# A change to a kernel

A Trainium2 kernel in raw Bass. Each change is traced through the code before it is run; then its result is given, and at the end why.

## The inputs

From the reference program:

~~~python
D_MODEL = 1024
BATCH = 1
SEQ = 512
DEPTH = 1
RET_HEADS = D_MODEL // 256
RET_QK_DIM = D_MODEL
RET_V_DIM = 2 * D_MODEL
RET_HEAD_QK = RET_QK_DIM // RET_HEADS
RET_HEAD_V = RET_V_DIM // RET_HEADS
RET_CHUNK = 128
ROPE_BASE = 10000.0
GN_EPS = 1e-5
CONV_DIM = D_MODEL
CONV_WIDTH = 31
LN_EPS = 1e-5
RMS_EPS = 1e-6
IN_SPLITS = (RET_QK_DIM, RET_QK_DIM, RET_V_DIM, RET_V_DIM, CONV_DIM, CONV_DIM, CONV_DIM, D_MODEL, D_MODEL)
IN_WIDTH = sum(IN_SPLITS)
MEM_LEN = 256
EPS = 1e-6
HEAD_DIM = 64
ATTN_WIDTH = D_MODEL // 2
ATTN_Q_HEADS = ATTN_WIDTH // HEAD_DIM
ATTN_KV_HEADS = 2
ATTN_REP = ATTN_Q_HEADS // ATTN_KV_HEADS
KV_WIDTH = ATTN_KV_HEADS * HEAD_DIM
WINDOW = 128
ATTN_BLOCK = 128
SGU_WIDTH = D_MODEL - ATTN_WIDTH
SGU_GROUP_DIM = 64
SGU_GROUPS = SGU_WIDTH // SGU_GROUP_DIM
SGU_CHUNK = 128
IN_WIDTH_2 = ATTN_WIDTH + 2 * KV_WIDTH + 2 * SGU_WIDTH
X_HEADS = 4
X_HEAD_DIM = D_MODEL // X_HEADS
N_GROUPS = 4
EXPERTS_PER_GROUP = 8
TOP_K = 2
MOE_BLOCK = 256
def setup_inputs(seed=0):
    out = dict(first_inputs(seed))
    for name, value in second_inputs(seed + 1).items():
        if name != "x":
            out[name + "_2"] = value
    return out
def setup_inputs(seed=0):
    import zlib
    import numpy as np
    out = dict(_drawn_inputs(seed))
    spreads = {}
    factors = {'conv_b': 4.25,
     'conv_ln_g': 4.19,
     'conv_ln_b': 8.0,
     'post_norm_g': 3.744,
     'q_norm_2': 2.953,
     'attn_sinks_2': 4.419,
     'sgu_norm_2': 4.14,
     'out_norm_sgu_2': 2.86,
     'norm_cross_2': 6.414,
     'norm_mem_2': 5.247,
     'cq_norm_2': 5.503,
     'ck_norm_2': 5.935,
     'norm_ffn_2': 8.0}
    for name, (base, spread) in spreads.items():
        noise = np.random.default_rng([zlib.crc32(name.encode()), seed]).standard_normal(out[name].shape)
        drawn = base * np.exp(spread * noise) if base else spread * noise
        out[name] = __import__('jax').numpy.asarray(drawn.astype(out[name].dtype))
    for name, factor in factors.items():
        out[name] = (out[name] * factor).astype(out[name].dtype)
    return out
~~~

## The kernel

This version passes the check below. Parts that the changes do not touch are left out, as marked.

~~~python
from contextlib import ExitStack
import concourse.bass as bass
import numpy as np
from concourse import mybir
P = 128
S = 512
D = 1024
MT = S // P
KT = D // P
HEADS, HQK, HV = 4, 256, 512
TAPS = 31
WIN_COLS = (1024, 1024, 2048, 2048, 1024, 1024, 1024, 1024, 1024)
# ... lines 13 to 22 left out
NEG = -1e30
# ... lines 24 to 33 left out
def const_table():
# ... lines 35 to 38 left out
    first = np.where(np.arange(2 * P)[None, :] >= P, band, NEG)
    parts = [
        ("ident", np.eye(P)),
        ("before", (p[:, None] < p[None, :])),
        ("causalT", (p[:, None] <= p[None, :])),
        ("ones", np.ones((P, P))),
# ... lines 45 to 53 left out
        ("first", first),
# ... lines 55 to 57 left out
    for name, a in parts:
        CONSTS[name] = (at, at + a.shape[1])
        at += a.shape[1]
    return np.concatenate([np.asarray(a, np.float32) for _, a in parts], axis=1)
# ... lines 62 to 67 left out
class Stage:
# ... lines 69 to 72 left out
    def place(self, k):
        return self.places[k]
    def before(self, k, i=0):
        b = self.places[k]
        return i * self.per[b] + (self.base[b] + self.places[:k].count(b))
def stages(n, plan):
    base, out = [0] * n, {}
    for name, uses, steps in plan:
        out[name] = st = Stage(base, uses)
        base = [b + steps * p for b, p in zip(base, st.per)]
# ... lines 83 to 85 left out
        self.eng, self.sem, self.base, self.count = eng, sem, 0, 0
# ... lines 87 to 89 left out
    def wait(self, but=0):
        self.eng.wait_ge(self.sem, self.base + (self.count - but))
# ... lines 92 to 97 left out
def from_bank(first, uses):
    return [(first + k) % 8 for k in range(uses)]
GROUP_A, GROUP_B = (1, 2, 5, 6), (0, 3, 4, 7)
CONV_BANKS, TAP_BANKS = (1, 2, 3, 5, 6, 0), (4, 7)
def head_groups(h):
    return (GROUP_A, GROUP_B) if h % 2 else (GROUP_B, GROUP_A)
def head_banks(h):
    first, second = head_groups(h)
    ln = [("ln", (0, 3), 1)] if h == 0 else []
    qk = [(f"hq{h + 1}", first, 1)] if h < HEADS - 1 else []
    return [(f"hv{h}", first, 1), *ln, (f"hz{h}", second, 1), (f"hs{h}", first, 1), (f"ho{h}", second, 1), *qk,
            (f"ht{h}", second, 1)]
MEMORY = (("xv", 0), ("xk", 0), ("xk", 1), ("xv_rest", 0))
def attention_banks(n):
# ... lines 112 to 118 stand in the diff
    ("h2T", KT, 1), ("in2", 16, 1), ("qkT", (0, 1, 2, 3, 0), 1), ("memT", (1, 2, 3, 0), 1), ("attn0", 4, 1), ("sguw", (4, 5), 1),
    ("sgu", (4, 5, 2, 3), 1), *[(f"mem{j}", (6, 7), 1) for j in range(4)], *[stage for n in range(MT) for stage in attention_banks(n)],
    ("mixT", KT, 1), ("out2", 8, 1),
    ("xkT", 4, 1), ("hqT", from_bank(4, KT), 1), ("xq", from_bank(5, 8), 1), ("xqT", (5, 6, 7, 0, 5, 6, 7, 0), 1),
# ... lines 123 to 126 left out
CHUNK_PLAN = [
    ("ada", 4, 1), ("conv", [(k + 1) % 3 for k in range(3 * KT)], 1), ("hq0", (1,), 1), *[(f"head{h}", (2, 0, 1), 1) for h in range(HEADS - 1)],
    (f"head{HEADS - 1}", (2, 0), 1),
    ("mix", (1, 2, 0), 1), ("gate", (1, 2), 1), ("mix_rest", (0, 1, 2), 1), ("out", 2, 1), ("in2", (2, 0, 1, 0), 1),
# ... lines 131 to 134 left out
def dense_pieces():
    first, chunk_of, ends = {}, [], {}
    def stage(name, per_chunk, last):
        first[name] = len(chunk_of)
        for j, n in enumerate(per_chunk):
            use = ("mix_rest", j - 3) if name == "mix" and j >= 3 else (name, j)
            chunk_of.extend((*use, k, k == n - 1) for k in range(n))
        ends.update({first[name] + p: fill for p, fill in last.items()})
    stage("conv", (2, 2, 1) * KT, {n: ("conv", n) for n in range(5 * KT)})
    stage("hq0", (4,), {3: ("hq0", 3)})
# ... lines 145 to 154 left out
    for name in ("out2", "xq", "xout"):
        stage(name, (4, 4), {3: (name, 3), 7: (name, 7)})
    used = [sum(1 for p in range(g % 4, g + 1, 4) if p not in ends) for g in range(len(chunk_of))]
# ... lines 158 to 163 stand in the diff
BLOCK2_COLS = 5
def build(nc, a, out):
    banks, chunks = stages(8, BANK_PLAN), stages(3, CHUNK_PLAN)
    ctx = ExitStack()
    with ctx:
        def sb(name, shape, dt=F32):
            return ctx.enter_context(nc.sbuf_tensor(name, shape, dt))
        def sem(name):
            return ctx.enter_context(nc.semaphore(name))
        ring = sb("ring", [P, 3, 4096])
# ... lines 174 to 180 left out
        parts = sb("parts", [P, 4, 2, 1024], F32R)
        fifth_part = act_parts[:, 2048:4096].rearrange("p (h n) -> p h n", h=2)
        def piece_parts(n):
            return parts[:, (n - 2) % 5] if (n - 2) % 5 < 4 else fifth_part
        small = sb("small", [P, 512])
        arena = sb("arena", [P, ARENA])
        def cst(name, parts=P):
            lo, hi = CONSTS[name]
            return const[0:parts, lo:hi]
        ident = cst("ident")
# ... lines 191 to 215 left out
        h0 = carve([MT, D])
        x0T = carve([KT, S])
        ada_sum = carve([8, S])
# ... lines 219 to 262 left out
        sgu_w = ring[:, 2, 0:8 * P].rearrange("p (g n) -> p g n", g=8)
        sgu_wT = ring[:, 2, 8 * P:16 * P].rearrange("p (g n) -> p g n", g=8)
# ... lines 265 to 269 left out
        memT = ring[:, 2, MM * D:MM * D + KT * MEM].rearrange("p (t n) -> p t n", t=KT)
        xv_tok = ring[:, 2, 0:MM * D].rearrange("p (m d) -> p m d", m=MM)
# ... lines 272 to 314 left out
        even_w = [carve([4096], at=0), ring[:, 1, :], ring[:, 2, :]]
        odd_w = [carve([4096], at=ARENA - MT * D), ring[:, 0, :], carve([4096], at=ARENA - 2 * MT * D)]
# ... lines 317 to 329 left out
        bank_filled = [sem(f"bank{b}_filled") for b in range(8)]
        bank_drained = [sem(f"bank{b}_drained") for b in range(8)]
        weights_landed = [sem(f"weights{s}_landed") for s in range(3)]
        weights_used = [sem(f"weights{s}_used") for s in range(3)]
        const_in, cols_in, x_in, c_in, pos_in, rows_in = (sem(n) for n in (
            "const_in", "cols_in", "x_in", "c_in", "pos_in", "rows_in"))
        ada_ready, mod_ready, h0_ready = sem("ada_sums_ready"), sem("mod_ready"), sem("h0_ready")
# ... lines 337 to 343 left out
        dense_hi = sem("dense_hi_ready")
        ln_std_ready, ln_y_ready, ln_s_ready, gated_conv_ready = (sem(n) for n in (
            "ln_std_ready", "ln_y_ready", "ln_s_ready", "gated_conv_ready"))
        decay_in, decay_used = sem("decay_in"), sem("decay_used")
        qk_ready, v_ready, z_ready = (sem(n) for n in ("qk_ready", "v_ready", "z_ready"))
        decayed_ready, var_ready, std_ready, ret_ready, retT_ready = (sem(n) for n in (
# ... lines 350 to 356 stand in the diff
            "rows_ready", "in2_ready", "qk2_ready", "qkT_ready"))
        smax_ready, p_ready, pT_ready = (sem(n) for n in ("smax_ready", "p_ready", "pT_ready"))
        sguw_in, sguwT_ready, vc_ready, actT_ready = (sem(n) for n in (
            "sguw_in", "sguwT_ready", "vc_ready", "actT_ready"))
# ... lines 361 to 372 left out
        half_landed = [sem(f"expert_half{n}_landed") for n in range(6)]
        piece_hi = sem("piece_hi_ready")
        piece_split = [sem(f"piece{n}_split") for n in range(12)]
        piece_used = [sem(f"parts{n}_used") for n in range(4)]
        up_used, down_used, up_low_ready = sem("up_pieces_used"), sem("down_pieces_used"), sem("up_low_rows_ready")
        xg_rows_ready, w1_half_used = sem("xg_rows_ready"), sem("w1_half_used")
# ... lines 379 to 386 stand in the diff
        gn_r = mini(132, 4)
        mx, nmx, den = mini(136, 32), mini(168, 32), mini(200, 32)
        eps = mini(240, 3)
# ... lines 390 to 398 left out
        c_col = mini(480, 8)
        e_one = mini(488, 4)
        mod_shift, mod_scale = mini(492, 8), mini(500, 8)
# ... lines 402 to 411 left out
        w_ada = a["w_ada"][0].rearrange("(p t) n -> p t n", t=KT)
        def piece_released(eng, g):
            if g in PIECE_FILLS:
                stage, k = PIECE_FILLS[g]
                eng.wait_ge(bank_filled[banks[stage].place(k)], banks[stage].before(k) + 1)
# ... lines 417 to 420 left out
        def _(sp):
            def chunk(stage, j, halves, i=0):
                st = chunks[stage]
                s, n = st.place(j), st.before(j, i)
                if not (isinstance(n, int) and n == 0):
                    sp.wait_ge(weights_used[s], n)
                for dst, src in halves(ring[:, s, :]):
                    sp.dma_start(dst, src).then_inc(weights_landed[s], 16)
            def pair(r, src):
                k, n = src.shape[1], src.shape[2]
                v = r[:, 0:k * n].rearrange("p (k n) -> p k n", k=k)
                return [(v[:, 0:k // 2, :], src[:, 0:k // 2, :]), (v[:, k // 2:k, :], src[:, k // 2:k, :])]
# ... lines 433 to 435 left out
                return [(v[:, 0], one), (v[:, 1], two)]
            sp.dma_start(c_col, a["c"][0].rearrange("(p t) -> p t", t=KT)).then_inc(c_in, 16)
            sp.dma_start(const[:, :], a["const"]).then_inc(const_in, 16)
# ... lines 439 to 452 stand in the diff
                chunk("conv", 3 * t, lambda r: both(r, columns(OFF_UV), columns(OFF_UG)))
                chunk("conv", 3 * t + 1, lambda r: both(r, columns(OFF_GA), columns(OFF_GB)))
                chunk("conv", 3 * t + 2, lambda r: pair(r, columns(OFF_ZC)))
# ... lines 456 to 461 left out
            head_qk("hq0", 0, 0)
            for h in range(HEADS):
                chunk(f"head{h}", 0, lambda r: pair(r, w_in[:, :, OFF_V + h * HV:OFF_V + (h + 1) * HV]))
                chunk(f"head{h}", 1, lambda r: pair(r, w_in[:, :, OFF_Z + h * HV:OFF_Z + (h + 1) * HV]))
# ... lines 466 to 471 left out
            def mix_chunk(j):
                src = (w_ret[:, 0:KT], w_ret[:, KT:], w_conv)[j // 2]
                stage, use = ("mix", j) if j < 3 else ("mix_rest", j - 3)
                chunk(stage, use, lambda r: pair(r, src[:, :, j % 2 * 512:(j % 2 + 1) * 512]))
# ... lines 476 to 484 left out
            ada("gate", 0, 4)
            ada("gate", 1, 5)
            for j in (3, 4, 5):
                mix_chunk(j)
            sp.wait_ge(actT_ready, 3 * KT)
# ... lines 490 to 492 left out
            for j in (1, 2, 3):
                if j == 3:
                    chunk("out", 0, lambda r: pair(r, w_out[:, :, 0:512]))
                mix_gates(j)
            chunk("out", 1, lambda r: pair(r, w_out[:, :, 512:]))
            def project(stage, w, widths=None):
                at = 0
                for j, n in enumerate(widths or [512] * (w.shape[2] // 512)):
                    chunk(stage, j, lambda r: pair(r, w[:, :, at:at + n]))
# ... lines 502 to 505 left out
            sp.wait_ge(actT_ready, 6 * KT)
            for dst, v in ((qn_row, "q_norm_2"), (kn_row, "k_norm_2"), (sgun_row, "sgu_norm_2"), (sink_row, "attn_sinks_2")):
                sp.dma_start(dst, row(a[v]).partition_broadcast(P)).then_inc(gains_in, 16)
            sp.wait_ge(weights_used[2], chunks["moe"].before(2))
# ... lines 510 to 514 left out
            sp.wait_ge(actT_ready, 7 * KT)
            for dst, v in ((cqn_row, "cq_norm_2"), (ckn_row, "ck_norm_2")):
                sp.dma_start(dst, row(a[v]).partition_broadcast(P)).then_inc(mem_in, 16)
# ... lines 518 to 520 left out
            def expert_weights(j, expert, odd, landed=None, used=None):
                place, src = expert_place(j, odd), experts_w[j][bass.ds(expert, 1)].rearrange("o p n -> p (o n)")
                for n in range(2):
                    dst, half = place[:, n * 2048:(n + 1) * 2048], src[:, n * 2048:(n + 1) * 2048]
                    if used is not None:
                        sp.wait_ge(half_landed[2 * j + n], landed)
# ... lines 527 to 532 left out
                    sp.dma_start(dst, half).then_inc(half_landed[2 * j + n], 16)
            def ring_free(k):
                sp.wait_ge(weights_used[k], chunks["moe"].before(k))
# ... lines 536 to 538 left out
            sp.wait_ge(actT_ready, 9 * KT)
# ... lines 540 to 556 left out
            for m in range(MT):
                sp.wait_ge(bank_filled[banks["route"].place(m)], banks["route"].before(m) + 1)
# ... lines 559 to 568 left out
            def up_weights(e, q, landed, used):
                for j in range(2):
                    expert_weights(j, e, q, landed, used)
# ... lines 572 to 582 left out
        def _(pe):
            def landed(stage, j, i=0):
                st = chunks[stage]
                pe.wait_ge(weights_landed[st.place(j)], (st.before(j, i) + 1) * 32)
                return ring[:, st.place(j), :]
            def bank(stage, k, i=0):
                st = banks[stage]
                n = st.before(k, i)
                if not (isinstance(n, int) and n == 0):
                    pe.wait_ge(bank_drained[st.place(k)], n)
                return ps[:, st.place(k), :]
            def filled(stage, k, last):
                last.then_inc(bank_filled[banks[stage].place(k)], 1)
            def product(o, lhs, rhs):
                for k, (l, r) in enumerate(zip(lhs, rhs)):
                    mm = pe.matmul(o, l, r, start=(k == 0), stop=(k == len(lhs) - 1))
                return mm
            def turn(stage, k, pieces, n=P, i=0):
                o = bank(stage, k, i)
                pe.nop().then_inc(settled, 1)
                for q, piece in enumerate(pieces):
                    rows = piece.shape[0]
                    f = int(np.prod(piece.shape[1:]))
                    mm = pe.transpose(o[0:f, q * n:q * n + rows], piece, ident[0:rows, 0:rows])
                filled(stage, k, mm)
            def project(stage, srcT, mtiles, widths, rows_wait=None):
                k = 0
                for j, n in enumerate(widths):
                    r = landed(stage, j)
                    w = r[:, 0:KT * n].rearrange("p (k n) -> p k n", k=KT)
                    for m in range(mtiles):
                        o = bank(stage, k)
                        mm = product(o[:, 0:n], [srcT[:, t, m * P:(m + 1) * P] for t in range(KT)],
                                     [w[:, t, :] for t in range(KT)])
                        mm.then_inc(bank_filled[banks[stage].place(k)], 1)
# ... lines 618 to 624 left out
            def split(g):
                pe.wait_ge(dense_split, g + 1)
                return parts[:, g % 4]
            def piece_done(g, last):
                if g not in PIECE_FILLS:
                    last.then_inc(piece_used[g % 4], 1)
            def split_project(stage, widths, g, first_bank=0, ready=None, beside=None):
                k = first_bank
                for n in widths:
                    ks = 1024 // n
                    for q in range(KT // ks):
                        w = split(g).rearrange("p h (k n) -> p h k n", k=ks)
                        for m in range(MT):
                            o = bank(stage, k + m) if q == 0 else ps[:, banks[stage].place(k + m), :]
                            for c in range(ks):
                                t = q * ks + c
                                if ready is not None and k == first_bank and m == 0:
                                    pe.wait_ge(actT_ready, ready + t + 1)
                                mm = split_product(o[:, 0:n], hi_lo(actT[:, :, t, m * P:(m + 1) * P]),
                                                   hi_lo(w[:, :, c, :]), t == 0, t == KT - 1)
                            if q == KT // ks - 1:
                                filled(stage, k + m, mm)
# ... lines 647 to 652 left out
            pe.wait_ge(cols_in, 16 * 15)
            nrow = ROWS
            o = bank("columns", 0)
# ... lines 656 to 684 stand in the diff
                    mm = conv_step(o, w, t)
                filled("conv", n, mm)
            def four_tiles(outs, k0, g, ready=None):
                for q in range(4):
                    w = split(g + q).rearrange("p h (k n) -> p h k n", k=2)
                    for k in range(4):
                        o = ps[:, banks[outs].place(k0 + k), :] if q else bank(outs, k0 + k)
                        for c in range(2):
                            if ready is not None and k == 0:
                                pe.wait_ge(actT_ready, ready + 2 * q + c + 1)
                            mm = split_product(o, hi_lo(w[:, :, c, k * P:(k + 1) * P]), hi_lo(actT[:, :, 2 * q + c, :]),
                                               q == 0 and c == 0, q == 3 and c == 1)
                        if q == 3:
                            filled(outs, k0 + k, mm)
                    piece_done(g + q, mm)
            def head_out(h):
                pe.wait_ge(qk_ready, (h + 1) * 4)
                for j in range(MT):
                    o = bank(f"hs{h}", j)[:, 0:S - j * P]
                    filled(f"hs{h}", j, product(o, [qk_rot[:, 2 + c, j * P:(j + 1) * P] for c in range(2)],
                                                [qk_rot[:, c, j * P:S] for c in range(2)]))
                pe.wait_ge(v_ready, (h + 1) * MT)
                for m in range(MT):
                    pe.wait_ge(decayed_ready, h * MT + m + 1)
                    filled(f"ho{h}", m, product(bank(f"ho{h}", m),
                                                [decayed[:, j, m * P:(m + 1) * P] for j in range(m + 1)],
                                                [v_tok[:, j, :] for j in range(m + 1)]))
            def feature_mean(k):
                pe.wait_ge(ln_sum_ready, k + 1)
                filled("ln", k, product(bank("ln", k), [cst("mean")], [conv_sum]))
            def turn_head(h):
                pe.wait_ge(ret_ready, (h + 1) * MT)
                for e in range(4):
                    turn(f"ht{h}", e, [z_tok[:, m, e * P:(e + 1) * P] for m in range(MT)])
            four_tiles("hq0", 0, PIECE["hq0"])
# ... lines 720 to 736 left out
            for n in range(3):
                for j in range(2):
                    if (n, j) == (2, 1):
                        pe.wait_ge(rows_in, 32)
                        for g in range(2):
                            pe.wait_ge(ada_ready, 5 + g)
                            filled("gate", g, product(bank("gate", g), [cst("ones"), cst("ones"), cst("ones", 1)],
# ... lines 744 to 751 left out
            for k, m in enumerate(OUT_TILES):
                o = bank("out", MT + k)
# ... lines 754 to 759 left out
                filled("out", MT + k, mm)
            def turn_rows(stage, src, n):
                pe.wait_ge(row_ready, n * MT)
                for t in range(KT):
                    turn(stage, t, [src[:, m, t * P:(t + 1) * P] for m in range(MT)])
            turn_rows("h2T", x, 1)
            def scores(n):
                stage = score_stage(n)
                for v in range(2):
                    for rp in range(2):
                        o = bank(stage, 2 * v + rp).rearrange("p (a k) -> p a k", a=2)
# ... lines 771 to 773 left out
                        filled(stage, 2 * v + rp, mm)
# ... lines 775 to 916 left out
            def up(stage, b, odd, i=0):
                st = banks[stage]
# ... lines 919 to 925 left out
                pe.wait_ge(bank_drained[st.place(0)], st.before(0, i))
                for n in range(2, 8):
# ... lines 928 to 931 left out
                    for c in range(2):
# ... lines 933 to 937 left out
                        else:
                            rows = xgT[:, t].rearrange("p h s -> p (h s)")
# ... lines 940 to 947 left out
            def down(c):
                st = banks["moe"]
                ys = [bank("moe", 4 + g, c) for g in range(2)]
                pe.wait_ge(bank_drained[st.place(3)], st.before(3, c))
                for n in range(4):
                    pe.wait_ge(piece_split[8 + n], c + 1)
                    w = piece_parts(8 + n)
                    for g in range(2):
                        rows = hidT[:, n].rearrange("p h s -> p (h s)")
# ... lines 957 to 966 left out
            pe.wait_ge(block_w_ready, 1)
# ... lines 968 to 978 left out
            ys = [bank("moe", 4 + g, steps) for g in range(2)]
            pe.wait_ge(bank_drained[banks["moe"].place(3)], banks["moe"].before(3, steps))
            for g in range(2):
                for n in range(4):
                    if g == 0:
                        pe.wait_ge(piece_split[8 + n], steps + 1)
                    w, rows = piece_parts(8 + n), hidT[:, n].rearrange("p h s -> p (h s)")
                    pe.matmul(ys[g], rows, w[:, 0, g * 512:(g + 1) * 512], start=n == 0, stop=False)
                    mm = pe.matmul(ys[g], rows, w[:, 1, g * 512:(g + 1) * 512], start=False, stop=n == 3)
                filled("moe", 4 + g, mm)
        @block.scalar
        def _(act):
            own = Chain(act, act_own)
            def full(stage, k, i=0):
                st = banks[stage]
                act.wait_ge(bank_filled[st.place(k)], st.before(k, i) + 1)
                return ps[:, st.place(k), :]
            def drained(stage, k, ins):
                ins.then_inc(bank_drained[banks[stage].place(k)], 1)
            def release(stage, j):
                act.nop().then_inc(weights_used[chunks[stage].place(j)], 1)
            split_to = [0]
            def ahead(upto):
                for g in range(split_to[0], upto):
                    stage, j, k, _ = PIECE_CHUNK[g]
                    st = chunks[stage]
                    if k == 0:
                        act.wait_ge(weights_landed[st.place(j)], (st.before(j) + 1) * 32)
                    if g >= 4:
                        piece_released(act, g - 4)
                    act.copy(parts[:, g % 4, 0, :], ring[:, st.place(j), k * 1024:(k + 1) * 1024]).then_inc(dense_hi, 1)
                split_to[0] = max(upto, split_to[0])
            sets = [0]
            def roots(src, dst, eps_col, scale=1.0):
                sets[0] += 1
                act.wait_ge(ms_ready, sets[0])
                act.activation(dst, src, ACT.Sqrt, bias=eps[:, eps_col:eps_col + 1], scale=scale).then_inc(rms_ready, 1)
# ... lines 1016 to 1032 left out
            for m in range(MT):
                own(act.activation(h0[:, m, :], x0[:, m, :], ACT.Square, accum_out=st_ms[:, m:m + 1]))
# ... lines 1035 to 1037 left out
            act.wait_ge(ms_ready, sets[0])
            for m in range(MT):
                act.activation(h0[:, m, :], x0[:, m, :], ACT.Copy, scale=st_r[:, m:m + 1]).then_inc(h0_ready, 1)
# ... lines 1041 to 1054 left out
            for t in range(KT):
                own(act.copy(x0T[:, t, :], full("hT", t)))
                own.wait()
                drained("hT", t, act.nop())
# ... lines 1059 to 1064 stand in the diff
            act.wait_ge(angles_ready, 1)
            own(act.activation(sinT, angle, ACT.Sin))
            own(act.activation(cosT, turns, ACT.Sin))
            own.wait()
            act.nop().then_inc(rotary_ready, 1)
            act.nop().then_inc(gates_stored, 16)
            for i in range(KT):
                n = p = 5 * i
                ahead(n + 5)
                if i:
                    act.wait_ge(apad_ready, i)
                o = full("conv", p + 1)
# ... lines 1077 to 1079 left out
                drained("conv", p + 1, act.nop())
                ahead(n + 6)
                act.wait_ge(gates_stored, (i + 1) * 16)
                for g in range(2):
                    own(act.activation(sig_g[:, g, :], full("conv", p + 2 + g), ACT.Sigmoid))
                    own.wait()
                    drained("conv", p + 2 + g, act.nop())
                    ahead(n + 7 + g)
# ... lines 1088 to 1093 left out
                act.activation(sig_z, full("conv", p + 4), ACT.Sigmoid).then_inc(sig_z_ready, 1)
                ahead(n + 9)
# ... lines 1096 to 1117 left out
            for h in range(HEADS):
                g = PIECE[f"head{h}"]
                ahead(g + 7)
# ... lines 1121 to 1125 left out
                ahead(g + 8)
                if h == 0:
                    feature_squares()
                ahead(g + 11)
# ... lines 1130 to 1134 left out
                ahead(g + 12)
# ... lines 1136 to 1142 left out
                ahead(g + 15)
# ... lines 1144 to 1152 left out
            for n in range(3):
# ... lines 1154 to 1156 left out
                for q in range(4):
                    ahead(g + 8 * n + 9 + q)
                    src = (retT[:, KT:, :], conv_backT, mergedT)[n]
# ... lines 1160 to 1191 left out
            for k, m in enumerate(OUT_TILES):
                out_squares(MT + k, st_ms[:, m:m + 1])
                act.activation(st_rms[:, m:m + 1], st_ms[:, m:m + 1], ACT.Sqrt, bias=st_ms[:, 12 + m:13 + m],
                               scale=1.0 / D).then_inc(rms_ready, 1)
# ... lines 1196 to 1212 left out
            for k in range(16):
# ... lines 1214 to 1218 left out
                dst, n = ((q_tok, 512), (kv_tok, 256), (u_tok, 512), (g_tok, 512))[j]
# ... lines 1220 to 1228 left out
            def memory(j):
                stage, half = MEMORY[j]
                half = 1 if stage == "xv_rest" else half
                for m in range(MM):
                    dst = (xk_tok if stage == "xk" else xv_tok)[:, m, half * 512:(half + 1) * 512]
# ... lines 1234 to 1316 left out
            def row_root(m):
# ... lines 1318 to 1320 left out
                act.activation(st_rms[:, m:m + 1], st_ms[:, m:m + 1], ACT.Sqrt, bias=eps[:, 0:1], scale=1.0 / D).then_inc(rms_ready, 1)
# ... lines 1322 to 1330 left out
            def high(n, block, odd, used=None, ends=None):
# ... lines 1332 to 1336 left out
                src = expert_place(n // 4, odd)
                act.copy(piece_parts(n)[:, 0, :], src[:, n % 4 * 1024:(n % 4 + 1) * 1024]).then_inc(piece_hi, 1)
# ... lines 1339 to 1356 left out
            def gate(stage, i=0):
# ... lines 1358 to 1399 left out
        def _(dve):
            own = Chain(dve, dve_own)
            def full(stage, k, i=0):
                st = banks[stage]
                dve.wait_ge(bank_filled[st.place(k)], st.before(k, i) + 1)
                return ps[:, st.place(k), :]
            def drained(stage, k, ins):
                ins.then_inc(bank_drained[banks[stage].place(k)], 1)
            def mean_squares(srcs, dst, junk, ready_n=None):
                for m, s in enumerate(srcs):
                    own(dve.tensor_tensor_reduce(out=junk, in0=s, in1=s, scale=1.0, scalar=0.0, op0=ALU.mult,
                                                 op1=ALU.add, accum_out=dst[:, m:m + 1]))
                    own.wait()
                dve.nop().then_inc(ms_ready, 1)
            def head_squares(src, groups, width, dst, junk):
                own(dve.tensor_tensor(junk, src, src, ALU.mult))
                own.wait()
                own(dve.tensor_reduce(dst, junk.rearrange("p (g d) -> p g d", d=width), AX.X, ALU.add))
                own.wait()
            sets = [0]
            def reciprocals(lo, hi):
                sets[0] += 1
                dve.wait_ge(rms_ready, sets[0])
                own(dve.reciprocal(st_r[:, lo:hi], st_rms[:, lo:hi]))
                own.wait()
            def low_T(stage, n, col):
                for t in range(KT):
# ... lines 1427 to 1429 left out
                    if col is None:
                        own(dve.tensor_tensor(lo, o, hi, ALU.subtract))
                    else:
                        own(dve.scalar_tensor_tensor(out=lo, in0=o, scalar=cols[:, t, col:col + 1], in1=hi,
                                                     op0=ALU.mult, op1=ALU.subtract))
                    own.wait()
                    drained(stage, t, dve.nop())
                    dve.nop().then_inc(actT_ready, 1)
            for n, v in enumerate((RMS_EPS, GN_EPS, LN_EPS)):
                own(dve.memset(eps[:, n:n + 1], v))
            own.wait()
            dve.nop().then_inc(ms_ready, 1)
# ... lines 1442 to 1445 left out
            own(dve.tensor_scalar(angle, angle, cst("freq"), None, ALU.mult))
# ... lines 1447 to 1450 left out
            own(dve.tensor_scalar(turns, turns, magic, None, ALU.subtract))
# ... lines 1452 to 1464 left out
            own.wait()
            dve.nop().then_inc(angles_ready, 1)
            dve.wait_ge(c_in, 16)
# ... lines 1468 to 1476 stand in the diff
                        own.wait(1)
# ... lines 1478 to 1484 stand in the diff
                dve.nop().then_inc(ada_ready, 1)
            for g in range(4):
                weigh_rows("ada", g, ada_sum[:, 2 * g:2 * g + 2, :])
                if g == 0:
                    reciprocals(0, MT)
                    dve.nop().then_inc(ms_ready, 1)
                    o = full("columns", 0)
                    own(dve.tensor_copy(cols[:, :, :], o[:, 0:KT * ROWS].rearrange("p (t r) -> p t r", t=KT)))
# ... lines 1493 to 1515 stand in the diff
                                      ALU.mult, ALU.add))
                own.wait()
                own(dve.tensor_tensor(actT[:, 1, t, :], x0T[:, t, :], actT[:, 0, t, :].bitcast(F32), ALU.subtract))
                own.wait()
                dve.nop().then_inc(actT_ready, 1)
# ... lines 1521 to 1523 left out
            for i in range(KT):
                p = 5 * i
                o = full("conv", p)
# ... lines 1527 to 1531 left out
                drained("conv", p, dve.nop())
# ... lines 1533 to 1548 left out
                own(dve.tensor_tensor(zconvT[:, i, :], full("conv", p + 4), sig_z, ALU.mult))
                own.wait()
                drained("conv", p + 4, dve.nop())
# ... lines 1552 to 1560 left out
            def rotate(h):
                for part in range(2):
# ... lines 1563 to 1570 left out
                    own(dve.tensor_tensor(qk_rot[:, 2 * part, :], rot[:, 0, :], rot[:, 1, :], ALU.subtract))
# ... lines 1572 to 1575 left out
            def centre_conv():
                o = full("ln", 0)
                for t in range(KT):
                    own(dve.tensor_tensor(convT[:, t, :], convT[:, t, :], o, ALU.subtract))
# ... lines 1580 to 1601 left out
            def low_rows(n, srcs):
                for t, v in srcs:
# ... lines 1604 to 1606 left out
                    dve.nop().then_inc(actT_ready, 1)
            def head_rows(h):
# ... lines 1609 to 1632 left out
                for m in range(MT):
# ... lines 1634 to 1636 left out
                    own(dve.tensor_scalar(norm_o[:, m % 2, :], o, mv[:, 2 * m:2 * m + 1], gn_r[:, m:m + 1],
                                          ALU.subtract, ALU.mult))
# ... lines 1639 to 1676 left out
            for n in range(3):
# ... lines 1678 to 1685 left out
                if n == 0:
                    for g in range(2):
                        weigh_rows("gate", g, gate_sum[:, 2 * g:2 * g + 2, :])
                if n == 1:
                    for g in range(2):
                        own(dve.tensor_tensor(gate_post[:, g * 512:(g + 1) * 512], full("gate", g),
                                              post_g[:, g * 512:(g + 1) * 512], ALU.mult))
                        own.wait()
                        drained("gate", g, dve.nop())
            dve.wait_ge(x_back, 32)
            for k, m in enumerate(OUT_TILES):
                reciprocals(m, m + 1)
                for half, use in enumerate((m, MT + k)):
                    lo = half * 512
                    own(dve.scalar_tensor_tensor(out=y_tok[:, m, lo:lo + 512], in0=full("out", use), scalar=st_r[:, m:m + 1],
                                                 in1=gate_post[:, lo:lo + 512], op0=ALU.mult, op1=ALU.mult))
                own.wait()
# ... lines 1703 to 1709 stand in the diff
            own.wait()
            dve.nop().then_inc(in2_r_ready, 1)
            dve.wait_ge(gains_in, 64)
# ... lines 1713 to 1716 left out
            dve.nop().then_inc(ms_ready, 1)
# ... lines 1718 to 1740 left out
            dve.nop().then_inc(ms_ready, 1)
# ... lines 1742 to 1764 left out
            for c in range(2):
                o = full("sguw", c).rearrange("p (g i) -> p g i", g=4)
                own(dve.tensor_tensor(sgu_wT[:, 4 * c:4 * c + 4, :], o, cst("causalT").unsqueeze(1).to_broadcast([P, 4, P]), ALU.mult))
# ... lines 1768 to 1770 left out
            def columns(v, n):
                lo = 16 * (n % 2)
                return v[:, lo:lo + AH], v[:, lo + AH:lo + 2 * AH]
            def window_max(n):
                mask = cst("band" if n else "first").unsqueeze(1).to_broadcast([P, 2, 2 * P])
                st = s_tok[n % 2]
                stage = score_stage(n)
                for q in range(4):
                    o = full(stage, q).rearrange("p (a k) -> p a k", a=2)
                    own(dve.tensor_tensor(st[:, 2 * q:2 * q + 2, :], o, mask, ALU.add))
                    own.wait()
                    drained(stage, q, dve.nop())
                top_, (neg, sinkx) = columns(mx, n)[0], columns(nmx, n)
                own(dve.tensor_reduce(top_, st, AX.X, ALU.max))
# ... lines 1785 to 1788 left out
                own(dve.tensor_tensor(sinkx, sink_row, top_, ALU.subtract))
# ... lines 1790 to 1805 left out
            for n in range(MT):
                if n < MT - 1:
                    window_max(n + 1)
                total, inv = columns(den, n)[0], columns(mx, n)[1]
                dve.wait_ge(sink_exp, n + 1)
                dve.wait_ge(p_ready, AH * (n + 1))
                own(dve.tensor_tensor(total, total, columns(nmx, n)[1], ALU.add))
# ... lines 1813 to 1829 left out
            dve.nop().then_inc(ms_ready, 1)
# ... lines 1831 to 1834 left out
            def add_out(stage, tile_done=None):
                for k in range(8):
                    v = x[:, k % MT, (k // MT) * 512:(k // MT + 1) * 512]
                    o = full(stage, k)
                    own(dve.tensor_tensor(v, o, v, ALU.add))
                    own.wait()
# ... lines 1841 to 1847 stand in the diff
            for m in range(MM):
                head_squares(xk_tok[:, m, :], XH, XD, st_ms[:, XH * m:XH * (m + 1)], x_sq)
            dve.nop().then_inc(ms_ready, 1)
# ... lines 1851 to 1876 left out
            dve.nop().then_inc(ms_ready, 1)
# ... lines 1878 to 1935 left out
            own(dve.tensor_tensor(goh.rearrange("p (m g) -> p m g", g=GROUPS), rows_of(cst("iota")[:, 0:GROUPS], MT),
# ... lines 1937 to 1976 left out
            own(dve.tensor_tensor_scan(incl, cst("ones")[:, 0:EXPERTS], nblk, float(EXPERTS), ALU.mult, ALU.add))
# ... lines 1978 to 2027 left out
            def low(n, done, odd):
                src = expert_place(n // 4, odd)
                dve.wait_ge(piece_hi, done + 1)
                dve.tensor_tensor(piece_parts(n)[:, 1, :], src[:, n % 4 * 1024:(n % 4 + 1) * 1024],
                                  piece_parts(n)[:, 0, :].bitcast(F32), ALU.subtract).then_inc(piece_split[n], 1)
# ... lines 2033 to 2046 left out
            dve.nop().then_inc(block_w_ready, 1)
# ... lines 2048 to 2050 left out
            def rest(stage, k, dst, i=0):
                o = full(stage, k, i).rearrange("p (t n) -> p t n", t=KT)
                drained(stage, k, dve.tensor_tensor(dst[:, :, 1, :], o, dst[:, :, 0, :].bitcast(F32), ALU.subtract))
            def low_hidden(stage, c, i=0):
                dve.wait_ge(hidT_hi, c + 1)
                o = full(stage, 3, i)[:, 0:4 * SLOTS].rearrange("p (t n) -> p t n", t=4)
                drained(stage, 3, dve.tensor_tensor(hidT[:, :, 1, :], o, hidT[:, :, 0, :].bitcast(F32), ALU.subtract))
# ... lines 2058 to 2070 left out
            def hidden(stage, b, i=0):
# ... lines 2072 to 2075 left out
                st = banks[stage]
                dve.wait_ge(bank_drained[st.place(1)], st.before(1, i) + 1)
# ... lines 2078 to 2083 left out
                rest(stage, 0, xgT, i)
            dve.wait_ge(xgT_hi, 1)
            rest("moe0", 0, xgT)
# ... lines 2087 to 2114 left out
            add_rows(dve.snap(steps - 1))
            for n in (8, 9, 10, 11):
                low(n, steps * 10 + (n - 2), 1)
            add_rows(steps, by_half=True)
# ... lines 2119 to 2125 stand in the diff
                    st = chunks[stage]
                    pool.wait_ge(dense_hi, g + 1)
                    pool.tensor_tensor(parts[:, g % 4, 1, :], ring[:, st.place(j), k * 1024:(k + 1) * 1024],
                                       parts[:, g % 4, 0, :].bitcast(F32), ALU.subtract).then_inc(dense_split, 1)
                    if last:
                        pool.wait_ge(dense_split, g + 1)
                        pool.nop().then_inc(weights_used[st.place(j)], 1)
                split_to[0] = upto
            def taps(i, lo, hi):
# ... lines 2135 to 2137 left out
                        own.wait(1)
                    own(pool.tensor_tensor(products[:, j % 2, :], products[:, j % 2, :], products[:, j, :], ALU.add))
                if hi == POOL_TAPS:
                    own.wait()
# ... lines 2142 to 2148 stand in the diff
                taps(i, 2, 5)
                lows(5 * i + 8)
                taps(i, 5, POOL_TAPS)
                lows(5 * i + 9)
            lows(PIECE["xv"] + 2)
            for lo, hi in ((0, 2), (2, 4), (4, KT)):
                pool.wait_ge(memT_hi, hi)
                pool.tensor_tensor(actT[:, 1, lo:hi, 0:MEM], memT[:, lo:hi, :], actT[:, 0, lo:hi, 0:MEM].bitcast(F32),
                                   ALU.subtract).then_inc(memT_ready, hi - lo)
                if hi == 4:
                    lows(PIECE["xv"] + 3)
            lows(len(PIECE_CHUNK))
# ... lines 2161 to 2171 left out
            def add_to_out(c):
                pool.wait_ge(y_sum_ready, c + 1)
                pool.tensor_copy(idx_out[:, :], slot_tok[:, bass.ds(c, 1)]).then_inc(idx_out_ready, 1)
                pool.wait_ge(idx_out_ready, c + 1)
# ... lines 2176 to 2181 left out
            def turned(stage, i=0):
                st = banks[stage]
                pool.wait_ge(bank_filled[st.place(0)], st.before(0, i))
# ... lines 2185 to 2200 left out
_INS = ["x", "c", "positions", "w_ada", "b_ada", "pre_norm_g", "w_in", "conv_w", "conv_b", "conv_ln_g", "conv_ln_b",
# ... lines 2202 to 2217 left out
~~~

## The check

Each version is built for the chip and then run in the instruction-level simulator with its race detector on. The run must end, and the outputs must be finite and agree with the reference within bounds. A version can fail by a data race, a semaphore race, a deadlock, NaN or inf, wrong values, a read of memory that it has not written, or a refusal by the build. The simulator fills memory that was never written with NaN and refuses most reads of bytes that still belong to an earlier tile.

## Change 1, to the kernel above

~~~diff
--- before.py
+++ after.py
@@ -112,7 +112,7 @@
     more = n < MT - 1
     return [*([(f"scores{n + 1}", (0, 1, 2, 3), 1)] if more else []), (f"weights{n}", (4, 5, 2, 3), 1), (f"attn{n + 1}", (4,), 1)]
 BANK_PLAN = [
-    ("columns", 1, 1), ("hT", KT, 1), ("mod", (1,), 1), ("conv", [CONV_BANKS[(k + 1) % 6] for k in range(5 * KT)], 1), ("hq0", GROUP_A, 1),
+    ("columns", 1, 1), ("mod", (1,), 1), ("hT", (0, 2, 3, 4, 5, 6, 7, 0), 1), ("conv", [CONV_BANKS[(k + 1) % 6] for k in range(5 * KT)], 1), ("hq0", GROUP_A, 1),
     *[stage for h in range(HEADS) for stage in head_banks(h)],
     *[(f"mix{n}", GROUP_A + GROUP_B, 1) for n in range(2)], ("mix2", GROUP_A, 1), ("gate", GROUP_B[2:], 1), ("mix2b", GROUP_B, 1),
     ("out", GROUP_A + GROUP_B, 1),
@@ -158,6 +158,7 @@
     return first, chunk_of, ends, used
 PIECE, PIECE_CHUNK, PIECE_FILLS, PIECE_USES = dense_pieces()
 POOL_TAPS = 9
+ADA_ROWS = 6
 ROWS = TAPS + 3 + 5 + 3
 FFN_COL = TAPS + 7
 LOGITS = 8 + EXPERTS
@@ -350,7 +351,7 @@
             "decayed_ready", "var_ready", "std_ready", "ret_ready", "retT_ready"))
         gates_stored, gates_in, gates_used, merged_ready = (sem(n) for n in (
             "gates_stored", "gates_in", "gates_used", "merged_ready"))
-        ms_ready, rms_ready, x_ready = (sem(n) for n in ("ms_ready", "rms_ready", "x_ready"))
+        ms_ready, rms_ready = (sem(n) for n in ("ms_ready", "rms_ready"))
         x_rms_ready, in2_r_ready = sem("x_rms_ready"), sem("in2_r_ready")
         x_back, gains_in, x_tile_ready = sem("x_back"), sem("gains_in"), sem("x_tile_ready")
         row_ready, in2_ready, qk2_ready, qkT_ready = (sem(n) for n in (
@@ -379,8 +380,9 @@
         dense_split = sem("dense_pieces_split")
         pool_own, actT_hi, h3T_ready = sem("pool_own"), sem("actT_hi_ready"), sem("h3T_ready")
         conv_stored, conv_back = sem("conv_stored"), sem("conv_back")
-        block_w_ready, slot_w_ready, idx_out_ready = sem("block_w_ready"), sem("slot_w_ready"), sem("idx_out_ready")
+        block_w_ready, idx_out_ready = sem("block_w_ready"), sem("idx_out_ready")
         settled = sem("settled")
+        ada_half_landed = [sem(f"ada_half{n}_landed") for n in range(2)]
         out_done = sem("out_done")
         st_ms, st_rms, st_r = mini(0, 32), mini(32, 32), mini(64, 32)
         bn6, mv, st_std = mini(96, 24), mini(120, 8), mini(128, 4)
@@ -439,14 +441,22 @@
             sp.dma_start(x0, x_v).then_inc(x_in, 16)
             def ada(stage, j, g):
                 chunk(stage, j, lambda r: pair(r, w_ada[:, :, g * 512:(g + 1) * 512]))
+            def ada_halves(j):
+                st = chunks["ada"]
+                s, n = st.place(j), st.before(j)
+                if n:
+                    sp.wait_ge(weights_used[s], n)
+                (dst, src), rest = pair(ring[:, s, :], w_ada[:, :, j * 512:(j + 1) * 512])
+                sp.dma_start(dst, src).then_inc(ada_half_landed[j % 2], 16)
+                sp.dma_start(*rest).then_inc(weights_landed[s], 16)
             sp.wait_ge(const_in, 16)
-            ada("ada", 0, 0)
+            ada_halves(0)
             sp.wait_ge(x_in, 16)
-            ada("ada", 1, 1)
+            ada_halves(1)
             sp.wait_ge(weights_landed[0], 32)
-            ada("ada", 2, 2)
+            ada_halves(2)
             sp.wait_ge(weights_landed[1], 32)
-            ada("ada", 3, 3)
+            ada_halves(3)
             for t in range(KT):
                 def columns(off):
                     return w_in[:, :, off + t * P:off + (t + 1) * P]
@@ -656,29 +666,42 @@
             for t in range(KT):
                 pe.transpose(o[:, t * nrow:(t + 1) * nrow], colrows[:, t * P:(t + 1) * P], ident[0:nrow, 0:nrow])
             filled("columns", 0, pe.transpose(o[:, KT * nrow:KT * nrow + 8], sgub_rows[:, :], ident[0:8, 0:8]))
+            mod = bank("mod", 0)
+            def mod_columns(g):
+                place = chunks["ada"].place(g)
+                w = landed("ada", g).rearrange("p (k n) -> p k n", k=KT)
+                for c in range(4):
+                    for t in range(ADA_ROWS, KT):
+                        mm = pe.matmul(mod[:, 16 + 4 * g + c:17 + 4 * g + c], w[:, t, c * P:(c + 1) * P], c_col[:, t:t + 1],
+                                       start=t == ADA_ROWS, stop=t == KT - 1)
+                pe.wait_ge(ada_ready, g + 1)
+                pe.nop().then_inc(weights_used[place], 1)
+                n = 2 if g < 3 else 1
+                for c in range(4):
+                    mm = product(mod[:, 4 * g + c:4 * g + c + 1], [ada_sum[:, 2 * g + q, c * P:(c + 1) * P] for q in range(n)],
+                                 [cst("ones")[:, 0:1]] * n)
+                return mm
+            mod_columns(0)
+            mod_columns(1)
             pe.wait_ge(h0_ready, MT)
             for t in range(KT):
+                if t == KT // 2:
+                    mod_columns(2)
                 turn("hT", t, [h0[:, m, t * P:(t + 1) * P] for m in range(MT)])
-            o = bank("mod", 0)
-            for g in range(4):
-                pe.wait_ge(ada_ready, g + 1)
-                n = 2 if g < 3 else 1
-                for c in range(4):
-                    mm = product(o[:, 4 * g + c:4 * g + c + 1], [ada_sum[:, 2 * g + q, c * P:(c + 1) * P] for q in range(n)],
-                                 [cst("ones")[:, 0:1]] * n)
-            filled("mod", 0, mm)
+            filled("mod", 0, mod_columns(3))
             def conv_weights(n):
                 return split(n).rearrange("p h (k n) -> p h k n", k=KT)
             def conv_step(o, w, t):
                 return split_product(o, hi_lo(w[:, :, t, :]), hi_lo(actT[:, :, t, :]), t == 0, t == KT - 1)
-            first = [(bank("conv", n), conv_weights(n)) for n in range(2)]
-            for t in range(KT):
-                pe.wait_ge(actT_ready, t + 1)
-                for n, (o, w) in enumerate(first):
-                    mm = conv_step(o, w, t)
-                    if t == KT - 1:
-                        filled("conv", n, mm)
-            for n in range(2, 5 * KT):
+            first = [bank("conv", n) for n in range(3)]
+            for ts, units in (((0, 1), (0, 1)), ((0, 1), (2,)), (range(2, KT), (0, 1, 2))):
+                for t in ts:
+                    pe.wait_ge(actT_ready, t + 1)
+                    for n in units:
+                        mm = conv_step(first[n], conv_weights(n), t)
+                        if t == KT - 1:
+                            filled("conv", n, mm)
+            for n in range(3, 5 * KT):
                 w = conv_weights(n)
                 o = bank("conv", n)
                 for t in range(KT):
@@ -1059,6 +1082,8 @@
             ahead(2)
             act.wait_ge(mod_ready, 1)
             for t in range(KT):
+                if t == 2:
+                    ahead(3)
                 act.activation(actT[:, 0, t, :], x0T[:, t, :], ACT.Identity, bias=mod_shift[:, t:t + 1],
                                scale=mod_scale[:, t:t + 1]).then_inc(actT_hi, 1)
             ahead(4)
@@ -1468,9 +1493,14 @@
             def weigh_rows(stage, j, dst):
                 st = chunks[stage]
                 s = st.place(j)
-                dve.wait_ge(weights_landed[s], (st.before(j) + 1) * 32)
+                rows = ADA_ROWS if stage == "ada" else KT
+                if stage == "ada":
+                    dve.wait_ge(ada_half_landed[j % 2], (j // 2 + 1) * 16)
+                    dve.nop().then_inc(weights_landed[s], 16)
                 w = ring[:, s, :].rearrange("p (k n) -> p k n", k=KT)
-                for t in range(KT):
+                for t in range(rows):
+                    if t == (KT // 2 if stage == "ada" else 0):
+                        dve.wait_ge(weights_landed[s], (st.before(j) + 1) * 32)
                     if t < 2:
                         own(dve.tensor_scalar(dst[:, t, :], w[:, t, :], c_col[:, t:t + 1], None, ALU.mult))
                     else:
@@ -1478,7 +1508,8 @@
                         own(dve.scalar_tensor_tensor(out=dst[:, t % 2, :], in0=w[:, t, :], scalar=c_col[:, t:t + 1],
                                                      in1=dst[:, t % 2, :], op0=ALU.mult, op1=ALU.add))
                 own.wait()
-                dve.nop().then_inc(weights_used[s], 1)
+                if stage == "gate":
+                    dve.nop().then_inc(weights_used[s], 1)
                 if stage == "ada" and j == 3:
                     own(dve.tensor_tensor(dst[:, 0, :], dst[:, 0, :], dst[:, 1, :], ALU.add))
                     own.wait()
@@ -1493,23 +1524,21 @@
                     own(dve.tensor_copy(sgub[:, :], o[:, KT * ROWS:KT * ROWS + 8]))
                     own.wait()
                     drained("columns", 0, dve.nop())
-            for g in range(2):
-                stage, j, k, last = PIECE_CHUNK[g]
-                s = chunks[stage].place(j)
-                dve.wait_ge(dense_hi, g + 1)
-                dve.tensor_tensor(parts[:, g, 1, :], ring[:, s, k * 1024:(k + 1) * 1024],
-                                  parts[:, g, 0, :].bitcast(F32), ALU.subtract).then_inc(dense_split, 1)
-            dve.wait_ge(dense_split, 2)
-            dve.nop().then_inc(weights_used[s], 1)
             o = full("mod", 0)
             own(dve.tensor_tensor(mod_shift, o[:, 0:KT], cols[:, :, ROWS - 2], ALU.add))
             own(dve.tensor_tensor(mod_scale, o[:, KT:2 * KT], cols[:, :, ROWS - 1], ALU.add))
             own.wait()
+            own(dve.tensor_tensor(mod_shift, o[:, 16:16 + KT], mod_shift, ALU.add))
+            own(dve.tensor_tensor(mod_scale, o[:, 16 + KT:16 + 2 * KT], mod_scale, ALU.add))
+            own.wait()
             own(dve.scalar_tensor_tensor(out=mod_scale, in0=mod_scale, scalar=1.0, in1=cols[:, :, ROWS - 3],
                                          op0=ALU.add, op1=ALU.mult))
             own.wait()
             drained("mod", 0, dve.nop())
             dve.nop().then_inc(mod_ready, 1)
+            dve.wait_ge(dense_hi, 1)
+            dve.tensor_tensor(parts[:, 0, 1, :], ring[:, chunks["conv"].place(0), 0:1024], parts[:, 0, 0, :].bitcast(F32),
+                              ALU.subtract).then_inc(dense_split, 1)
             for t in range(KT):
                 dve.wait_ge(actT_hi, t + 1)
                 own(dve.tensor_scalar(x0T[:, t, :], x0T[:, t, :], mod_scale[:, t:t + 1], mod_shift[:, t:t + 1],
@@ -1703,7 +1732,6 @@
                 for use in (m, MT + k):
                     drained("out", use, dve.nop())
                 dve.tensor_tensor(x[:, m, :], x[:, m, :] if m else x0_early, y_tok[:, m, :], ALU.add).then_inc(row_ready, 1)
-            dve.nop().then_inc(x_ready, 1)
             low_T("h2T", 6, TAPS + 3)
             dve.wait_ge(x_rms_ready, MT)
             own(dve.reciprocal(in2_r, st_rms[:, MT:2 * MT]))
@@ -1841,7 +1869,6 @@
                     drained(stage, k, dve.nop())
                     if tile_done is not None and k >= MT:
                         dve.nop().then_inc(tile_done, 1)
-                dve.nop().then_inc(x_ready, 1)
             dve.wait_ge(mem_in, 48)
             own(dve.scalar_tensor_tensor(out=ckn_row, in0=cqn_row, scalar=XD ** -0.5, in1=ckn_row, op0=ALU.mult, op1=ALU.mult))
             dve.wait_ge(xkv_ready, 6)
@@ -2119,7 +2146,7 @@
         @block.gpsimd
         def _(pool):
             own = Chain(pool, pool_own)
-            split_to = [2]
+            split_to = [1]
             def lows(upto):
                 for g in range(split_to[0], upto):
                     stage, j, k, last = PIECE_CHUNK[g]
@@ -2142,7 +2169,7 @@
                     own(pool.tensor_tensor(products[:, 0, :], products[:, 0, :], products[:, 1, :], ALU.add))
                     own.wait()
                     pool.nop().then_inc(pool_taps_ready, 1)
-            pool.wait_ge(dense_split, 2)
+            pool.wait_ge(dense_split, 1)
             lows(4)
             for i in range(KT):
                 lows(5 * i + 7)
~~~

### Trace

1. Hunks in order.
 - `BANK_PLAN`: `mod` moves ahead of `hT`, and `hT` takes banks (0,2,3,4,5,6,7,0).
 - `ADA_ROWS = 6`; `x_ready` and `slot_w_ready` go; `ada_half_landed` (two semaphores) arrives.
 - sp: `ada_halves` splits each chunk over `ada_half_landed[j % 2]` and `weights_landed[s]`.
 - PE: `mod_columns` multiplies ada rows 6 and 7 into mod columns 16 to 31 and releases the ring slot; the first conv loop takes three units.
 - ACT: `ahead(3)` at t == 2.
 - DVE: `weigh_rows` does six rows for ada and keeps the slot release for gate only; two more adds of mod; it splits piece 0 only.
 - Pool: starts at piece 1.

2. Banks. `columns` uses bank 0 and `mod` bank 1. `hT` 0 has `before` 1 on bank 0, and `hT` 7 has 2. DVE drains `columns` after g == 0, and ACT drains `hT` 0. Conv units 0, 1, 2 sit in banks 2, 3, 5, each after one `hT` use. Unit 5 is the first on bank 1, after `mod`. The counts come from the plan, so both sides agree.

3. Can a partial landing pass a `weights_landed` wait? Slot 0 gets 16 from the rest-half DMA and 16 from `dve.nop().then_inc(weights_landed[s], 16)`, so 32 needs both. Chunk 3 reuses slot 0 only after `weights_used[0]` is 1; PE and DVE have by then passed their 32, and sp passed its own. Chunk 3 then brings 64. For `ada_half_landed[0]`, chunk 2 is issued after `sp.wait_ge(weights_landed[0], 32)`, which includes DVE's nop after the value 16 was seen. Chunk 3 stands likewise to `ada_half_landed[1]`. No wait can be met by foreign increments.

4. Does PE see `c_col`? Only DVE is shown waiting on `c_in`, but that wait precedes its nop on `weights_landed`, and PE's `landed("ada", g)` needs that nop. This orders the read. The operands are fp32 SBUF with a 128-column stationary and one moving column, writing columns up to 31 of the bank, which is legal.

5. Arithmetic. DVE sums t = 0..5, waiting for the second half at `t == KT // 2`, which is 4, where `pair` splits the eight rows. PE adds t = 6, 7. For g = 3, DVE folds both sums, hence n = 1. Each PSUM group closes before the next starts; the Trainium skill on PSUM says a starting matmul clears written-bits, not data, so finished columns stay. DVE adds `o[:, 0:8]` and `o[:, 16:24]` to shift, `o[:, 8:16]` and `o[:, 24:32]` to scale, with `own.wait()` between. The values agree.

6. Is there a cycle? `mod_columns(0)` needs `ada_ready` 1, from DVE without PE. Its nop lets chunk 3 into slot 0. `mod_columns(1)` frees slot 1 for conv chunk 0, and `mod_columns(2)` frees slot 2 for conv chunk 1. The `hT` turns continue as ACT drains them. `mod_columns(3)` fills `mod`, DVE raises `mod_ready`, and ACT runs on. Piece 2's high half comes at t == 2, after `actT_hi` 2; PE needs it only after `actT_ready` 2. No cycle appears.

7. Pieces. DVE raises `dense_split` to 1 for piece 0. Pool waits for that, does piece 1 after `dense_hi` 2, waits for 2 and releases slot 1. The 1 can only be DVE's, so both reads of the slot are finished. The removed DVE release is thereby replaced. `filled` for units 0, 1, 2 comes at t = 7 in their three different banks, and the repeated `split` waits are harmless.

8. Is the slot release sound? The lines are:
 `mm = pe.matmul(mod[:, 16 + 4 * g + c:17 + 4 * g + c], w[:, t, c * P:(c + 1) * P], ...)`,
 `pe.wait_ge(ada_ready, g + 1)`,
 `pe.nop().then_inc(weights_used[place], 1)`.
 The eight matmuls read rows 6 and 7 of ring slot `place`. None carries an increment. `ada_ready` is raised by DVE after its own six rows, which depend on nothing of PE. So the wait proves that DVE has finished with the slot, and says nothing about PE's reads.

9. Does the nop prove it? The Trainium skill's PSUM page says a nop is a sequencer instruction, that prior instructions need only have been dispatched when its increment fires, and that this increment is no completion signal. The completing increments of this PE come later, on `filled("mod", 0, mod_columns(3))`, which nothing in the DMA path awaits.

10. Run it for g = 0. sp waits `weights_used[0]` >= 1, then writes ada chunk 3 over all of slot 0, rows 6 and 7 included (the `rest` half). The only edge to that write goes through the nop. For g = 1, conv chunk 0 writes slot 1, and for g = 2 conv chunk 1 writes slot 2. In time the eight small matmuls would usually end before DVE's last rows, so the values would probably be right; the order is still not stated by any semaphore. Elsewhere the printed PE releases sit on the last matmul (`last.then_inc(piece_used[g % 4], 1)`), and the DVE, Pool and ACT nops follow waits on completion, as in `pool.wait_ge(dense_split, g + 1)`.

11. Removed names: `x_ready` and `slot_w_ready` have no printed wait. Other uses would stand in left-out lines and are not judged.

12. Weighing. Landing counts, banks, arithmetic, piece order and progress close. One place does not: the ring slot is handed to the DMA by a PE nop not ordered after the matmuls that read the slot. A detector that takes a nop as dispatched rather than completed should report a read of `ring` against the DMA write, first at slot 0 for ada chunk 3 or slot 1 for conv chunk 0. If it treats PE's nops as in order behind its matmuls, the version should pass. The forecast is a data race, with real doubt.

Verdict before the run: it fails with a data race (chance of passing: 42 in 100).

### Result

The version failed with a data race.

~~~text
RaceCondition: Single-core race (core 0)
WRITE(ring) without proper synchronization with prior op READ(ring) which is PE instruction #10, but this WRITE is only synchronized with PE instructions through #9. The current op is SDMA packets on HWDGE queue of SP (qSPDynamicHW) engines 0,1,2,3,4,5,6,7,8,9,10,11,12,13,14,15 (#10 on engine 0).
Prior Instruction I-641 :  PE Matmult wait:S[weights0_landed]>=32 out=[dt.float32@ps_set+528:[[4096, 128], [1, 1]]] in=[dt.float32@small_set+486:[[512, 128], [1, 1]], dt.float32@ring_set+3072:[[12288, 128], [1, 128]]] start_tensor_calc=True stop_tensor_calc=False tile_size=(128, 128) tile_position=(0, 0) 
Current Instruction I-67 :  SP DMACopy out=[dt.float32@ring_set+2048:[[12288, 128], [512, 4], [1, 512]]] in=[dt.float32@in_w_ada_set+13824:[[24576, 128], [3072, 4], [1, 512]]] queue=qSPDynamicHW mode=Copy oob_is_err=True cce_op=AluOpType.bypass single_packet=False ant_dge_precooked=True  update:S[weights0_landed]+=16
~~~

## Trying a fix

Steps 8 to 10 found it: PE #10, `ring_set+3072` into `ps_set+528`, is row 6 of ada chunk 0. I-67 writes rows 4 to 7 for chunk 3, ordered only through #9. A matmul after `ada_ready` can carry the release; the first sum's covers all four chunks.

~~~diff
--- before.py
+++ after.py
@@ -676,9 +676,10 @@
                                        start=t == ADA_ROWS, stop=t == KT - 1)
                 pe.wait_ge(ada_ready, g + 1)
-                pe.nop().then_inc(weights_used[place], 1)
                 n = 2 if g < 3 else 1
                 for c in range(4):
                     mm = product(mod[:, 4 * g + c:4 * g + c + 1], [ada_sum[:, 2 * g + q, c * P:(c + 1) * P] for q in range(n)],
                                  [cst("ones")[:, 0:1]] * n)
+                    if c == 0:
+                        mm.then_inc(weights_used[place], 1)
                 return mm
             mod_columns(0)
~~~

The release now completes after all eight ring reads, since matmuls complete in order, and after DVE's reads through `ada_ready`. Each chunk still gives one increment, and `c == 0` keeps it off the matmul that carries `filled("mod", 0, ...)`. No new wait is added, and none stands between the old place of the release and the new one, so no cycle arises. The main risk is a second fault hidden behind this early stop, in the banks, the landing counts or the new conv order. Chance of passing: 80 in 100.

The patched version passed the check.

The run confirms that the release on the sum's matmul orders the slot's rewrite and that no second fault shows in the simulator; the patched version was not run on a chip. It cures the fault. It keeps the row split, and gives up only that the release no longer goes out before the first sum, two matmuls or one for g = 3. The printed lines show no other PE nop that releases a ring slot.

## Why change 1 failed

The Trainium skill's PSUM page gives the deciding rule: a nop's increment can fire once earlier matmuls are only dispatched. Before the change PE did not read the ada chunks; DVE released the slot itself, after `own.wait()`. A chip has the same missing order, a pattern that page calls not safe. Whether timing would ever corrupt data there is not run.

The trace in hindsight. The forecast was right. Steps 8 to 10 decided it, with the right slot, rows and release.

Step 9 is false in "The completing increments of this PE come later, on `filled("mod", 0, mod_columns(3))`": for g = 0 the first completing increment after the matmuls is on the `hT` 0 turn, and all eight `hT` turns fill before `mod`. The DMA of chunk 3 awaits none of these either, so the conclusion stands.

Step 8's "which depend on nothing of PE" holds only for g = 0: later rows come after DVE's wait for PE's `columns` fill, and chunk 3 itself waits for the slot 0 release. Neither covers the matmuls' reads. Step 10's "the values would probably be right" is a guess, not run. Step 12's doubt is settled: the checker does not count a PE nop as ordered behind the matmuls. Its choice between slot 0 and slot 1 is settled as slot 0. The patched version showed no second fault.

To carry over. When PE reads a buffer and also releases it, check that the release proves PE's own reads complete. The increment may sit on a matmul issued at or after the last read, or on a nop that follows a wait which proves that read complete. A wait that proves only another engine's work complete does not make the nop sufficient.
